# A change to a kernel

A Trainium2 kernel in raw Bass. Each change is traced through the code before it is run; then its result is given, and at the end why.

## The inputs

From the reference program:

~~~python
D_MODEL = 1024
BATCH = 1
SEQ = 256
DEPTH = 2
CTX_LEN = 256
GRID_W = 64
N_HEADS = 8
HEAD_DIM = 64
V_DIM = 2 * HEAD_DIM
QK_W = N_HEADS * 2 * HEAD_DIM
ATTN_WIDTH = N_HEADS * V_DIM
N_FGROUPS = 4
FGROUP_DIM = 128
FOURIER_WIDTH = N_FGROUPS * FGROUP_DIM
F_OFF = 2 * QK_W + ATTN_WIDTH
G_OFF = F_OFF + FOURIER_WIDTH
IN_WIDTH = G_OFF + 2 * D_MODEL
D_FF = 2816
AXIS_DIM = HEAD_DIM // 2
ROPE_BASE = 10000.0
Q_BLOCK = 128
N_MOD = 9
EPS = 1e-6
DEPTH_2 = 1
HEAD_DIM_A = 64
WIDTH_A = D_MODEL // 2
N_HEADS_A = WIDTH_A // HEAD_DIM_A
HEAD_DIM_B = 64
WIDTH_B = D_MODEL // 2
N_HEADS_B = WIDTH_B // HEAD_DIM_B
CONV_K = 5
CHUNK = 64
N_DIR = 2
N_GROUPS = 4
EXPERTS_PER_GROUP = 8
N_EXPERTS = N_GROUPS * EXPERTS_PER_GROUP
TOP_K = 2
D_EXPERT = D_MODEL // 4
N_MOD_2 = 6
NEG_INF = -1e30
SPLIT_WIDTHS = (3 * WIDTH_A, WIDTH_A, 2 * N_DIR * N_HEADS_A,
                2 * WIDTH_B, WIDTH_B, WIDTH_B, 2 * N_DIR * N_HEADS_B, 2 * D_MODEL)
D_IN = sum(SPLIT_WIDTHS)
def setup_inputs(seed=0):
    out = dict(first_inputs(seed))
    for name, value in second_inputs(seed + 1).items():
        if name != "x":
            out[name + "_2"] = value
    return out
def setup_inputs(seed=0):
    import zlib
    import numpy as np
    out = dict(_drawn_inputs(seed))
    spreads = {}
    factors = {'b_mod': 3.855,
     'b_gate': 8.0,
     'lam_params': 3.078,
     'subln_g': 2.938,
     'ada_b_2': 4.746,
     'norm_mix_g_2': 8.0,
     'norm_ffn_g_2': 8.0,
     'gdn_norm_g_2': 8.0,
     'mlstm_i_bias_2': 64.0,
     'mlstm_f_bias_2': 3.054,
     'mlstm_norm_g_2': 64.0,
     'final_norm_g_2': 8.107}
    for name, (base, spread) in spreads.items():
        noise = np.random.default_rng([zlib.crc32(name.encode()), seed]).standard_normal(out[name].shape)
        drawn = base * np.exp(spread * noise) if base else spread * noise
        out[name] = __import__('jax').numpy.asarray(drawn.astype(out[name].dtype))
    for name, factor in factors.items():
        out[name] = (out[name] * factor).astype(out[name].dtype)
    return out
~~~

## The kernel

This version passes the check below. Parts that the changes do not touch are left out, as marked.

~~~python
import itertools
import math
from contextlib import ExitStack
import numpy as np
import concourse.bass as bass
from concourse import mybir
ALU = mybir.AluOpType
ACT = mybir.ActivationFunctionType
AX = mybir.AxisListType
F32 = mybir.dt.float32
F32R = mybir.dt.float32r
D = 1024
# ... lines 13 to 30 left out
C3 = {"tri": (0, 128), "iota": (128, 512), "pick": (640, 256), "g8": (896, 8), "g4": (904, 4), "jcol": (908, 4),
      "jrow": (912, 16), "erow": (928, 32), "pcol": (960, 1), "crow": (961, 7)}
# ... lines 33 to 106 left out
    def inc(self, *event, by=1):
        self.n += by
        if event:
            self.mark(*event)
        return self.sem, by
# ... lines 112 to 131 left out
def ffn_units(l, f):
    out = []
    for half in range(2):
        c = 0
        for m in (1, 1, 2, 2, 2, 2, 1) if (l, f, half) == (0, 0, 0) else (2, 2, 2, 2, 2, 1):
            load = ("fin", l, f, half * 11 + c, m)
            for q in range(m):
                for x in range(2):
                    out.append((("in", l, f, half, c + q, x), load, (q, x), (q, x) == (0, 0), (q, x) == (m - 1, 1)))
            c += m
        for j2 in range(4):
            load = ("fout", l, f, half, j2)
            for q in range(2):
                for part in range(2):
                    out.append((("out", l, f, half, 2 * j2 + q, part), load, (q, part), (q, part) == (0, 0),
                                (q, part) == (1, 1)))
    return out
def mix_units(l, kind):
    out = []
    if kind == "in":
        loads = [("win", l, c * 512, 512) for c in (2, 3, 0, 1)] + [("winv", l, 2048 + c * 512, 512) for c in range(2)] \
            + [("win", l, 3072, 512)]
        for load in loads:
            for q in range(4):
                out.append(((kind, l, len(out)), load, q, q == 0, q == 3))
        return out
    def unit(load, q, n):
        out.append(((kind, l, len(out)), load, q, q == 0, q == n - 1))
    for j in range(8):
        unit(("wgate", l, 1, j // 4), j % 4, 4)
        unit(("wfour", l), j, 8)
    for j in range(8):
        unit(("wgate", l, 0, j // 4), j % 4, 4)
        unit(("wattn", l, j // 4), j % 4, 4)
    for j in range(8):
        unit(("wo", l, j // 4), j % 4, 4)
    return out
GATE_F, FOUR, GATE_L, ATTN, LAST = [lambda j, o=o, d=d: o + d * j for o, d in ((0, 2), (1, 2), (16, 2), (17, 2), (32, 1))]
GATE_A, GATE_B = 4160, 5184
# ... lines 171 to 177 stand in the diff
def slots_of(p):
    kind, n = QUADS[p]
    return range(4 * n, 4 * n + 4) if kind == "first" else range(MAIN + 4 * n, MAIN + 4 * n + 4)
def expert_loads():
    out = []
    for g in range(FOURS // 2):
        quads = (2 * g, 2 * g + 1)
        out += [("eup", n, h) for h in range(2) for p in quads for n in slots_of(p)]
        out += [("edn", n, 0) for p in quads for n in slots_of(p)]
    return out
WIDTH = {"wmodk": 4096, "wmod": 4096, "ada": 4096, "fout": 2816, "win": 4096, "winv": 4096, "wgate": 4096, "wo": 4096, "wfour": 4096, "wattn": 4096,
         "win2": 4096, "gates2": 2048, "br2": 4096, "wout2": 4096, "router": 288}
def width(load):
    return 2048 * load[4] if load[0] == "fin" else WIDTH[load[0]]
def load_order():
    out = [("wmodk", ch) for ch in FIRST_CHUNKS[0:2]]
    def feeder(units, ahead):
        units = list(units)
        def get():
            while units and get.n < get.i + ahead + 1:
                u = units.pop(0)
                get.n += 1
                if u[3]:
                    out.append(u[1])
            get.i += 1
        get.i = get.n = 0
        return get
    def ffn(l, f):
        get = feeder(ffn_units(l, f), AHEAD["ffn"])
        mods = ModSteps(MODS[l, f])
        def fill(n):
            out.extend(load for load, c, q, first, last in mods.take(n) if first)
        for half in range(2):
            for p in range(11):
                get()
                if (l, f, half, p) == (0, 0, 0, 0):
                    out.insert(len(out) - 1, ("wmodk", FIRST_CHUNKS[2]))
                    out.append(("wmodk", FIRST_CHUNKS[3]))
# ... lines 216 to 240 left out
    out.append(("gates2",))
    out.extend(("win2", o, 512) for o in (512, 0, 1024, 1536, 2080, 2592, 3104, 3616, GATE_B, GATE_B + 512, GATE_A))
    out.extend([("br2", 0), ("win2", GATE_A + 512, 512), ("br2", 1), ("wout2", 0), ("wout2", 1)])
    out.append(("router",))
    return out
def interleave(gens, window, apart=0):
    gens, live, turns = iter(gens), [], apart
    while True:
        turns += 1
        while len(live) < window and (turns > apart or not live):
# ... lines 251 to 254 left out
            live.append(g)
# ... lines 256 to 264 left out
def program(nc, ws, cols_d, c0_d, c1_d, c2_d, c3_d, eup_d, edn_d, out_d, known):
    with ExitStack() as ctx:
# ... lines 267 to 286 left out
        unit_full = [tally(f"unit{i}_full") for i in range(UNITS)]
# ... lines 288 to 294 left out
        extra_full = [tally(f"extra{i}_full") for i in range(UNITS)]
        masks = tally("pool_masks")
        mirrored = tally("pool_mirrored")
        X = sb("X", [128, 8, 512])
# ... lines 299 to 301 left out
        BIG = sb("BIG", [128, 24576])
        CA = sb("CA", [128, 2048])
# ... lines 304 to 312 left out
        RS = sb("RS", [128, 512])
# ... lines 314 to 328 left out
        def big(n, *shape):
            a = BIG[:, off[0]:off[0] + n]
# ... lines 331 to 342 left out
        def over(name, word, shape):
            return nc.alloc_sbuf_tensor_at(name, shape, F32R, offset=arena + 4 * word)
        UH, UL = over("UH", 4096, [128, 8, 512]), over("UL", 8192, [128, 8, 512])
        HH, HL = over("HH", 12288, [128, 11, 512]), over("HL", 17920, [128, 11, 512])
        FS = [(over(f"fh{i}", o, [128, 1024]), over(f"fl{i}", o + 1024, [128, 1024]))
              for i, o in enumerate((23552, 25600, 0, 2048))]
        MGH, MGLA, MGLB = over("MGH", 16384, [128, 8, 512]), over("MGLA", 20480, [128, 6, 512]), over("MGLB", 27648, [128, 2, 512])
# ... lines 350 to 404 left out
        def low_parts(e, sp, new=None):
            for n in sp.to_make() if new is None else new:
# ... lines 407 to 409 left out
                e.tensor_tensor(lv, raw_tile(sp.units[n]), hv.bitcast(F32), ALU.subtract).then_inc(*low_done.inc("low", event))
# ... lines 411 to 419 left out
        cb_rows = [CA[:, 0:1024], CA[:, 1024:2048], BIG[:, 23552:24576]]
        sel = st[:, 58:60]
        mod_banks = {}
        Z = [BIG[:, 13824 + 512 * i:14336 + 512 * i] for i in range(4)]
        SCP = BIG[:, 10240:10496].rearrange("p (k c) -> p k c", c=32)
        first_squares = [BIG[:, 512 * k:512 * k + 512] for k in range(8)]
# ... lines 426 to 441 left out
        def dve_mods(e, mods, n, l, f):
            for load, c, q, first, last in mods.take(n):
# ... lines 444 to 452 left out
                if last:
# ... lines 454 to 460 left out
                    else:
                        v = M[:, load[1], :, 4 * ch:4 * ch + 4]
                        e.tensor_tensor(v, v, col(f"bmod{load[1]}", 4 * ch, 4).unsqueeze(1).to_broadcast([128, 2, 4]),
# ... lines 464 to 509 left out
        def act_begin(e):
# ... lines 511 to 518 left out
            for k in range(8):
                e.activation(first_squares[k], X[:, k, :], ACT.Square).then_inc(*act.inc("square", "load", k))
# ... lines 521 to 541 left out
        def dve_begin(e):
# ... lines 543 to 545 left out
            e.tensor_reduce(sel, ident.rearrange("p (g c) -> p c g", g=4)[:, 0:2, :], AX.X, ALU.add).then_inc(*dve.inc())
# ... lines 547 to 549 left out
        def dve_first_norm(e, name, segs, gain, scale, sp):
            def scaled(k):
# ... lines 552 to 556 left out
                e.tensor_tensor(u[:, :], X[:, k, :], NB[:, :], ALU.mult).then_inc(*dve.inc("scaled", name, k))
            def low(k):
# ... lines 559 to 571 left out
            for k in range(2):
                low_parts(e, sp, sp.next_one())
                low(k)
            low(2)
            low(3)
# ... lines 577 to 587 left out
            for k in range(4, 8):
                low(k)
        root, rinv = st[:, 48:52], st[:, 52:56]
        u_tiles = Ring([BIG[:, 8192 + 512 * i:8704 + 512 * i] for i in range(4)], book, known, "u tiles")
        def act_square(e, prev, k, T, gain=None, x=None):
            x = X[:, k, :] if x is None else x
            if k == 0:
                q = RS
# ... lines 596 to 607 left out
        def dve_square_sum(e, prev, k, T):
# ... lines 609 to 613 left out
            e.tensor_tensor(RS[:, 0:T], RS[:, 0:T], rot.of("square sum", prev, k)[:, 0:T], ALU.add).then_inc(
                *dve.inc("square sum", prev, k))
        def pe_stats(e, prev, T, nb_free):
# ... lines 617 to 619 left out
            for t in range(T // 128):
                e.matmul(NB[:, t:t + 1], RS[:, t * 128:t * 128 + 128], ones[:, 0:1], start=t == 0, stop=False,
# ... lines 622 to 627 left out
        def pe_means(e, prev, T, nb_free):
            e.wait_ge(*at("scaled", nb_free, 7))
            e.wait_ge(*at("square sum", prev, 6))
            e.matmul(NB[:, 0:T], ones, RS[:, 0:T], start=True, stop=False, skip_group_check=True)
# ... lines 632 to 640 left out
        def dve_gains(e, segs, gain, scale, ks=slice(0, 8)):
            nseg = len(segs)
            e.wait_ge(*dve.now())
            e.scalar_tensor_tensor(out=AB[:, 0:nseg, ks], in0=scale[:, :, ks], scalar=1.0,
                                   in1=gain[:, ks].unsqueeze(1).to_broadcast([128, nseg, ks.stop - ks.start]), op0=ALU.add,
                                   op1=ALU.mult).then_inc(*dve.inc())
        def act_square_half(e, prev, k, c):
# ... lines 648 to 657 left out
            e.activation(q[:, lo:hi], X[:, k, lo:hi], ACT.Square).then_inc(*act.inc("square", prev, k, c))
        def dve_square_sum_half(e, prev, held, k, c):
# ... lines 660 to 662 left out
            e.tensor_tensor(RS[:, lo:hi], RS[:, lo:hi], rot.of("square sum", prev, k)[:, lo:hi], ALU.add).then_inc(
# ... lines 664 to 666 left out
        def pe_means_first(e, prev, nb_free):
            e.wait_ge(*at("scaled", nb_free, 7))
            e.wait_ge(*at("square sum", prev, 6, 0))
            e.matmul(NB[:, 0:256], ones, RS[:, 0:256], start=True, stop=False, skip_group_check=True)
# ... lines 671 to 673 left out
        def pe_means_second(e, prev, held, name):
# ... lines 675 to 678 left out
            e.matmul(b[:, 0:256], ones, RS[:, 256:512], start=True, stop=False, skip_group_check=True)
# ... lines 680 to 694 left out
        def unsplit(k, lo, hi):
            return BIG[:, 4096 + 512 * k + lo:4096 + 512 * k + hi]
# ... lines 697 to 701 left out
        def dve_scaled(e, name, c, k):
# ... lines 703 to 705 left out
            e.scalar_tensor_tensor(out=unsplit(k, lo, hi), in0=X[:, k, lo:hi], scalar=AB[:, c, k:k + 1], in1=norm_bank(name, c),
# ... lines 707 to 802 left out
        def pe_first_halves(e, name, first, means, between):
            def part(g, c, k):
                unit, wh, wl, b, old = first[g]
                lo, hi = BOTH[c]
                if (c, k) == (0, 0):
                    if old:
                        e.wait_ge(*at(*old))
                    e.wait_ge(*at("low", unit))
# ... lines 811 to 831 left out
        def dve_last_norm(e, name, gain):
            e.wait_ge(*at("spread", name))
            for k in range(8):
                i = e.scalar_tensor_tensor(out=XN[:, k, :], in0=XN[:, k, :], scalar=gain[:, k:k + 1], in1=RS[:, 0:256],
# ... lines 836 to 839 left out
        def pe_pair_means(e, name, prev):
# ... lines 841 to 843 left out
            e.matmul(NB[:, 256:512], ones, RS[:, 256:512], start=True, stop=False, skip_group_check=True)
            e.matmul(NB[:, 256:512], small, RS[:, 0:256], start=False, stop=False, skip_group_check=True)
# ... lines 846 to 851 left out
            e.matmul(NB[:, 0:256], ones, RS[:, 0:256], start=True, stop=False, skip_group_check=True)
            e.matmul(NB[:, 0:256], ones, last[:, 0:256], start=False, stop=True, skip_group_check=True).then_inc(
                *sums.inc("stats", prev))
        def act_norm_pair(e, name, prev, shift):
# ... lines 856 to 859 left out
            e.activation(RS[:, 256:512], NB[:, 256:512], ACT.Exp, scale=-0.5).then_inc(*act.inc("spread", name))
# ... lines 861 to 868 left out
        def dve_norm_pair(e, name, first_gain, gain, scale):
# ... lines 870 to 873 left out
            for k in range(8):
                e.tensor_tensor(U[:, k, 0:256], X[:, k, 0:256], RS[:, 256:512], ALU.mult).then_inc(*dve.inc("scaled", name, k))
        def dve_first_block_out(e, first_gain, i):
            if i == 0:
                e.wait_ge(*at("first spread", "nmix"))
            for k in (2 * i, 2 * i + 1):
                e.scalar_tensor_tensor(out=X[:, k, 0:256], in0=X[:, k, 0:256], scalar=first_gain[:, k:k + 1],
# ... lines 881 to 884 left out
        def dve_add_x(e, name, j, b, gate, segs):
            for c, (lo, hi) in enumerate(segs):
                i = e.scalar_tensor_tensor(out=X[:, j, lo:hi], in0=b[:, lo:hi], scalar=gate[:, c, j:j + 1],
                                           in1=X[:, j, lo:hi], op0=ALU.mult, op1=ALU.add)
                i.then_inc(*dve.inc())
            dve.mark("x", name, j)
        def dve_add_half(e, name, j, c, b, gate):
            lo, hi = BOTH[c]
            e.scalar_tensor_tensor(out=X[:, j, lo:hi], in0=b[:, 0:256], scalar=gate[:, c, j:j + 1], in1=X[:, j, lo:hi],
# ... lines 894 to 905 left out
        def pe_ffn(e, l, f, prev, segs, nb_free):
# ... lines 907 to 915 left out
            for p in range(2):
                for x in range(2):
                    first.append(sp.use() + psum.take("gated", name, 0, p, x))
            def first_products(g, k):
                unit, wh, wl, b, old = first[g]
                if k == 0:
                    if old:
                        e.wait_ge(*at(*old))
                    e.wait_ge(*at("low", unit))
# ... lines 925 to 953 left out
            for half in range(2):
                for p in range(0 if half else 2, 11):
                    for x in range(2):
# ... lines 957 to 960 left out
                        e.wait_ge(*at("low", unit))
# ... lines 962 to 966 left out
                for j in range(8 - len(held)):
# ... lines 968 to 970 left out
                    for part, (k0, k1) in enumerate(((0, 8), (8, 11))):
                        unit, wh, wl = sp.use()
                        e.wait_ge(*at("low", unit))
# ... lines 974 to 980 left out
                for c in range(2 if held else 0):
                    lo, hi = BOTH[c]
                    for j, uses in zip(held, parts):
# ... lines 984 to 986 left out
                        for (unit, wh, wl), (k0, k1) in zip(uses, ((0, 8), (8, 11))):
                            if not c:
                                e.wait_ge(*at("low", unit))
# ... lines 990 to 1038 left out
        def dve_ffn(e, l, f, prev, segs, add=None):
# ... lines 1040 to 1055 left out
            def low(half, p):
# ... lines 1057 to 1059 left out
            for half in range(2):
                for p in range(11):
# ... lines 1062 to 1069 left out
                    if p:
                        low(half, p - 1)
                    dve_mods(e, mods, MOD_IN, l, f)
                low(half, 10)
# ... lines 1074 to 1091 left out
        qT = BIG[:, 8192:12288].rearrange("p (h t) -> p h t", t=512)
        kT = BIG[:, 12288:16384].rearrange("p (h t) -> p h t", t=512)
        fT = BIG[:, 16384:18432].rearrange("p (h t) -> p h t", t=512)
        Vt = [U[:, 2 * i:2 * i + 2, :].rearrange("p a b -> p (a b)") for i in (2, 3)] + [BIG[:, 18432:19456], BIG[:, 23552:24576]]
        PA = [BIG[:, 19456 + 512 * i:19968 + 512 * i] for i in range(8)]
        aT = [U[:, 2 * i:2 * i + 2, :].rearrange("p a (b c) -> p (a b) c", c=256) for i in range(2)]
        cos, sin = CA[:, 128:384], CA[:, 384:640]
        frT = [acc[0], acc[1], RS, CA[:, 0:512]]
        FH = over("FH", 20480, [128, 4, 512])
        FL = [nc.alloc_sbuf_tensor_at(f"FL{g}", [128, 512], F32R, offset=o)
              for g, o in enumerate((acc_at, acc_at + 2048, rs_at, arena + 4 * 28672))]
        AL = over("AL", 12288, [128, 8, 512])
        AH_LOW = over("AHL", 2048, [128, 4, 512])
        AH = [AH_LOW[:, k, :] for k in range(4)] + [over(f"AH{k}", 28672 + 512 * (k - 3), [128, 512])[:, :] for k in range(4, 7)] \
            + [FL[0][:, :]]
        SIDE = BIG[:, 12288:16384].rearrange("p (j t) -> p j t", t=512)
        G0, F0 = 16384, 18432
        GATE_LEAD = [(over("gh", G0, [128, 1024]), over("gl", G0 + 1024, [128, 1024])),
                     (over("f0h", F0, [128, 512]), over("f0l", F0 + 512, [128, 512]))]
# ... lines 1111 to 1130 left out
        def pe_mixer(e, l, prev, nb_free):
# ... lines 1132 to 1135 left out
            def tiles(out, n, xh, xl):
                unit, wh, wl = sp.use()
                e.wait_ge(*at("low", unit))
# ... lines 1139 to 1157 left out
            for c in range(2):
                bs = [psum.take("v", l, c, tt) for tt in range(4)]
                for q in range(4):
                    unit, wh, wl = sp.use()
                    e.wait_ge(*at("low", unit))
# ... lines 1163 to 1251 left out
            def branch(b, xh, xl, done):
                unit, wh, wl = sp.use()
                e.wait_ge(*at("low", unit))
# ... lines 1255 to 1260 left out
            for j in range(8):
# ... lines 1262 to 1272 left out
                branch(b, [FH[:, k, :] for k in range(4)], FL, None if j else "fr low")
# ... lines 1274 to 1289 left out
            for j in range(8 - len(held)):
# ... lines 1291 to 1294 left out
                e.wait_ge(*at("low", uses[0]))
# ... lines 1296 to 1299 left out
            for j, uses in last:
# ... lines 1301 to 1303 left out
                e.wait_ge(*at("low", uses[0]))
# ... lines 1305 to 1459 left out
        def pool_mirror(e, l):
            frT = [acc[0], acc[1], RS, CA[:, 0:512]]
# ... lines 1462 to 1469 left out
        def dve_mixer(e, l, prev, add):
# ... lines 1471 to 1510 left out
            for n, (h, s) in enumerate(jobs):
# ... lines 1512 to 1515 left out
                for qb in range(2):
                    z = 16 + (n % 2) * 16 + qb * 8
                    for c in range(2):
                        e.wait_ge(*at("score", l, n, qb, c))
                        e.tensor_reduce(st[:, z + c:z + c + 1], psum.of("p", l, n, qb, c)[:, 0:nk], AX.X, ALU.min).then_inc(
# ... lines 1521 to 1531 left out
            for g in range(4):
                e.wait_ge(*at("fr high", l, g))
                e.tensor_tensor(FL[g][:, 0:T], frT[g][:, 0:T], FH[:, g, 0:T].bitcast(F32), ALU.subtract).then_inc(
                    *dve.inc("fr low", l, g))
# ... lines 1536 to 1605 left out
        wT = X[:, :, 256:512]
        z_raw = X[:, 0:4, 256:512]
        qg = U[:, :, 256:512]
        blocks = BIG[:, uv_at:uv_at + 1024]
        system = BIG[:, uv_at + 1024:uv_at + 2048]
        terms = [BIG[:, uv_at + 2048 + 256 * i:uv_at + 2304 + 256 * i] for i in range(2)]
        expo_tiles = [BIG[:, uv_at + 2560 + 512 * i:uv_at + 3072 + 512 * i] for i in range(3)]
# ... lines 1613 to 1616 left out
        NEGR, CROSSR = over("NEGR", 28672 + 648, [128, 256]), over("CROSSR", 28672 + 904, [128, 256])
        IDR, ROWR = over("IDR", 28672 + 1160, [128, 128]), over("ROWR", 28672 + 1288, [128, 64])
# ... lines 1619 to 1622 left out
        def row_tile(i):
            return BIG[:, inv_at + 256 * i:inv_at + 256 * i + 256]
        XR, NX, SF, G, GC, BC, LK, LNK, LNQ, CR, AR, EA = [row_tile(i) for i in range(12)]
        vtok_at = 3072
        RHB, RHC, RHA, RHE = [over(n, 4096 + vtok_at + o, [128, 256])
                              for n, o in (("RHB", 512), ("RHC", 768), ("RHA", 1536), ("RHE", 1792))]
        RB = [BIG[0:64, inv_at + 256 * i:inv_at + 256 * i + 256] for i in range(9)] + [RS[0:64, 0:256], RS[0:64, 256:512]]
        MP = RB[10]
        RH4, RH5, RH7 = [over(f"RH{i}", 4096 + inv_at + o, [128, 256]) for i, o in ((4, 3328), (5, 3584), (7, 3840))]
        PICKA, PICKB = over("PICKA", 4096 + inv_at, [128, 1024]), over("PICKB", 4096 + uv_at, [128, 1024])
        SB = BIG[:, cross_at:cross_at + 4096].rearrange("p (s x) -> p s x", s=4)
        hbT = BIG[:, inv_at + 2304:inv_at + 3328].rearrange("p (f t) -> p f t", t=256)
        qb, kb, zs = zf, kf, qf
        og = BIG[:, 23552:24576].rearrange("p (f t) -> p f t", t=256)
        ym = BIG[:, uv_at + 2048:uv_at + 4096].rearrange("p (k t) -> p k t", t=256)
        gb = X[:, :, 256:512]
# ... lines 1639 to 1696 left out
        def dve_conv(e, tag, n):
# ... lines 1698 to 1702 left out
            for i in range(1, 5):
                before = dve.now()
                yield
                e.wait_ge(*before)
# ... lines 1707 to 1770 left out
        def mask_all(e, out, mask, dirs):
            m = mask[:, 0:256].rearrange("p (d i) -> p d i", d=2)
            if dirs is None:
                m = m[:, 0:1, :].unsqueeze(1).to_broadcast([128, 2, 2, 128])
            else:
                m = m.unsqueeze(2).to_broadcast([128, 2, 2, 128])
# ... lines 1777 to 1788 left out
        def act_pick(e, tag, pick):
            for dr in range(2):
                e.copy(pick[:, 512 * dr:512 * dr + 512].rearrange("p (h x) -> p h x", x=64),
                       CA[:, 512 + 32 * dr:520 + 32 * dr].unsqueeze(2).to_broadcast([128, 8, 64])).then_inc(*act.inc("pick", tag, dr))
# ... lines 1793 to 1945 left out
        def dve_blocks(e, h):
# ... lines 1947 to 1950 left out
            for g in range(4):
                p = slice(32 * g, 32 * g + 32)
                e.tensor_tensor(to[p], b[p, 0:256].rearrange("p (t i) -> p t i", t=2)[:, :, p].unsqueeze(1).to_broadcast([32, 2, 2, 32]),
# ... lines 1954 to 1956 left out
        def dve_invert(e):
# ... lines 1958 to 1961 left out
            for m in range(31):
                n = 31 - m
                t = terms[m % 2][:, 0:n * (m + 1)].rearrange("p (y x) -> p y x", x=m + 1)
                before = dve.now()
                yield
                e.wait_ge(*before)
                e.tensor_tensor(t, s[:, m + 1:32, m:m + 1].to_broadcast([128, n, m + 1]),
                                v[:, m:m + 1, 0:m + 1].to_broadcast([128, n, m + 1]), ALU.mult).then_inc(*dve.inc())
                before = dve.now()
                yield
                e.wait_ge(*before)
# ... lines 1973 to 2020 left out
        def dve_chunks(e, h):
            b = psum.of("products", h)
            e.wait_ge(*at("products sum", h))
            for x, (tag, to) in enumerate((("cross", CROSS), ("intra", intra))):
                e.wait_ge(*at(tag + " decay", h))
                e.tensor_tensor(to[:, h, :].rearrange("p (d i) -> p d i", d=2),
                                b[:, 256 * x:256 * x + 256].unsqueeze(1).to_broadcast([128, 2, 256]),
# ... lines 2028 to 2032 left out
        def dve_rhs(e, h):
# ... lines 2034 to 2036 left out
            for x, (src, o) in enumerate(((vtok, 64), (ktok, 0))):
                to = halves_of(r)[:, :, x, :].rearrange("p (d t) e -> p d t e", d=2)
                by = CTE[:, :, o + h:o + h + 33:32].rearrange("p t d -> p d t").unsqueeze(3).to_broadcast([128, 2, 2, 64])
                e.tensor_tensor(to, src[:, :, h * 64:h * 64 + 64].unsqueeze(1).to_broadcast([128, 2, 2, 64]), by, ALU.mult).then_inc(
# ... lines 2041 to 2141 left out
        def dve_kend(e, tag, s, by):
# ... lines 2143 to 2145 left out
            for dr in range(2):
                n, tt, pb = chunk_of(s, dr)
                e.tensor_tensor(kd[pb, :].rearrange("p (h e) -> p h e", e=64), ktok[pb, tt, :].rearrange("p (h e) -> p h e", e=64),
                                by[pb, tt, 32 * dr:32 * dr + 8].unsqueeze(2).to_broadcast([64, 8, 64]), ALU.mult).then_inc(
# ... lines 2150 to 2278 left out
        def act_gate_a(e, j):
            e.wait_ge(*at("gate a proj", j))
            e.activation(ym[:, j, :], psum.of("gate a", j)[:, 0:256], ACT.Sigmoid).then_inc(*act.inc("gate a", j))
        def dve_gate_a(e, j):
            e.wait_ge(*at("gate a", j))
            e.wait_ge(*at("branch proj", 0, j))
            e.tensor_tensor(ym[:, j, :], psum.of("branch", 0, j)[:, 0:256], ym[:, j, :], ALU.mult).then_inc(*dve.inc("branch", 0, j))
# ... lines 2286 to 2289 left out
        def dve_gates_b(e):
# ... lines 2291 to 2317 left out
            def mb(o, p=slice(0, 64)):
                return MP[p, o:o + 4].unsqueeze(2).to_broadcast([p.stop - p.start, 4, 64])
# ... lines 2320 to 2718 left out
        def dve_mlstm(e):
# ... lines 2720 to 2725 left out
            for h in range(8):
# ... lines 2727 to 2729 left out
                e.tensor_tensor(intra[:, h, :].rearrange("p (d i) -> p d i", d=2),
                                psum.of("intra b", h)[:, 0:256].unsqueeze(1).to_broadcast([128, 2, 256]),
# ... lines 2732 to 2787 left out
        row_logits = RS[0:36, 256:512]
        token_root = st[:, 60:62]
        ffn_shift = m2[:, 3]
        YH, YL = over("YH", 4096 + 12288, [128, 8, 256]), over("YL", 4096 + 14336, [128, 8, 256])
        out_sets = [tuple(over(f"{name}{i}", 4096 + o + 1024 * x, [128, 8, 128]) for x, name in enumerate(("oh", "ol")))
# ... lines 2793 to 2801 left out
        def dve_out_low(e, j):
            h, l = out_sets[j % 2]
            e.wait_ge(*at("high", ("out 2", j)))
            e.tensor_tensor(l[:, :, :], out_weights(j), h[:, :, :].bitcast(F32), ALU.subtract).then_inc(
                *low_done.inc("low", ("out 2", j)))
            if j % 4 == 3:
                low_done.mark("slot free", ("wout2", j // 4))
        def pe_merge(e):
# ... lines 2810 to 2812 left out
            def out(j, ks):
                h, l = out_sets[j % 2]
                if ks[0] == 0:
# ... lines 2816 to 2818 left out
                    e.wait_ge(*at("low", ("out 2", j)))
                    out.bank = b
                for k in ks:
                    if j == 0:
                        e.wait_ge(*at("ym low", k))
# ... lines 2824 to 2875 left out
            token_sums(RS, ss, True)
# ... lines 2877 to 2884 left out
        def act_merge(e):
            act_log_exp(e)
            for j in range(8):
                e.wait_ge(*at("merged 2", j))
                e.copy(YH[:, j, :], ym[:, j, :]).then_inc(*hi_done.inc("ym high", j))
# ... lines 2890 to 2898 left out
        def dve_merge(e):
            dve_gains(e, LAT, col("nffn"), m2[:, 4])
            def low(k):
                e.wait_ge(*at("ym high", k))
                e.tensor_tensor(YL[:, k, :], ym[:, k, :], YH[:, k, :].bitcast(F32), ALU.subtract).then_inc(*low_done.inc("ym low", k))
            for j in range(8):
                e.wait_ge(*at("branch proj", 1, j))
                e.tensor_tensor(gb[:, j, :], psum.of("branch", 1, j)[:, 0:256], gb[:, j, :], ALU.mult).then_inc(
                    *dve.inc("branch", 1, j))
                e.wait_ge(*dve.now())
                e.tensor_tensor(ym[:, j, :], ym[:, j, :], gb[:, j, :], ALU.add).then_inc(*dve.inc("merged 2", j))
                if j:
                    low(j - 1)
                if j in (5, 7):
                    dve_out_low(e, j // 6)
            low(7)
            e.wait_ge(*at("loaded", ("router",)))
            e.tensor_tensor(router_terms, router_w, ffn_shift[:, 0, :].unsqueeze(2).to_broadcast([128, 8, 36]), ALU.mult).then_inc(
                *dve.inc())
            e.wait_ge(*dve.now())
            e.tensor_reduce(router_sum.unsqueeze(2), router_terms.rearrange("p k n -> p n k"), AX.X, ALU.add).then_inc(
                *dve.inc("router terms"))
            e.tensor_tensor(router_w, router_w, AB[:, 0, :].unsqueeze(2).to_broadcast([128, 8, 36]), ALU.mult).then_inc(
                *dve.inc("router gains"))
            for j in range(8):
                if j > 1:
                    dve_square_sum(e, "mix2", j - 1, 256)
                if j == 3:
                    e.wait_ge(*at("router shift sums"))
                    e.tensor_copy(router_shift, tail_psum.of("router shift")[:, 0:36]).then_inc(*dve.inc("router shift"))
                if j == 7:
                    e.wait_ge(*at("router rows"))
                    e.tensor_copy(row_logits, NB[0:36, 0:256]).then_inc(*dve.inc("logit rows"))
                e.wait_ge(*at("out 2", j))
                dve_new_x(e, "mix2", j, tail_psum.of("x", "mix2", j)[:, 0:256], m2[:, 2], X[:, j, 0:256])
                if j < 6:
# ... lines 2935 to 2941 stand in the diff
        tri, iota = CA[:, 0:128], CA[:, 128:640]
        own = CA[:, 640:896].rearrange("p (a e) -> p a e", e=32)
        g8, g4, jcol, jrow = CA[:, 896:904], CA[:, 904:908], CA[:, 908:912], CA[:, 912:928]
        erow, pcol, crow = CA[:, 928:960], CA[:, 960:961], CA[:, 961:968]
        off[0] = 0
        def small(*shape):
            n = math.prod(shape)
            a = ACC[:, off[0]:off[0] + n]
            off[0] += n
            if len(shape) == 2:
                a = a.rearrange("p (a b) -> p a b", b=shape[1])
            elif len(shape) == 3:
                a = a.rearrange("p (a b c) -> p a b c", b=shape[1], c=shape[2])
            return a
        logit = small(2, 36)
        t4, gs, ex4 = small(2, 4), small(2, 4), small(2, 4)
        t32 = small(2, 4, 8)
        ing, t8, o1, o2, rest, wsum = (small(2, 8) for _ in range(6))
        m1, m2_, v1, v2, pg, ex, w1, w2 = (small(2, 1) for _ in range(8))
        picks, cmb, posn, pm, beyond, place = (small(2, 32) for _ in range(6))
        count, extra, upto, before = (small(32) for _ in range(4))
        ca, cb = small(2, 1), small(2, 1)
        theirs = small(4, 32)
# ... lines 2965 to 2972 stand in the diff
        up_psum = Ring([ps_tiles[4], ps_tiles[5]], book, known, "up psum")
        work_psum = Ring([ps_tiles[6], NB], book, known, "work psum")
        act_rot = Ring(rot_tiles, book, known, "act rot")
        eloads = expert_loads()
        last = [(len(loads) + i) % SLOTS for i in range(SLOTS)]
        wr_half = [(wr[last[i]][:, UNIT * h:UNIT * h + UNIT], ("slot free", loads[i - 4])) for i in range(4) for h in range(2)]
        wr_half[2], wr_half[4] = [(wr_half[2 * c + 2][0], ("low", ("out 2", 4 * c + 1))) for c in range(2)]
        places = [(wr[last[3]][:, UNIT:2 * UNIT], ("slot free", loads[-5]))]
        places += [(BIG[:, o:o + UNIT], ("mlstm out", 3)) for o in (0, 2048, 4096, 6144, 10240)]
        places.append((U[:, 4:8, :].rearrange("p a b -> p (a b)"), ("mlstm out", 3)))
        places += wr_half[0:2]
        places.append((BIG[:, 16384:16384 + UNIT], ("branch proj", 1, 7)))
# ... lines 2985 to 2997 stand in the diff
            place_of[load], free_with[load] = free.pop(0)
            if place_of[load] not in once:
                free.append((place_of[load], ("slot free", load)))
        issue_order = sorted(range(len(eloads)), key=lambda i: (late.get(i, i), i in late))
        def up_weights(n, h, k):
            t = places[place_of["eup", n, h]][0]
            return t.rearrange("p (k f) -> p k f", k=4)[:, k, :]
        def down_weights(n, q, h):
            t = places[place_of["edn", n, 0]][0]
            return t.rearrange("p (h q d) -> p h q d", h=2, q=2)[:, h, q, :]
        def sp_expert_loads(e):
            for i in issue_order:
                load = eloads[i]
                kind, n, h = load
                if n >= MAIN:
                    continue
                e.wait_ge(*at(*free_with[load]))
                m = place_of[load]
                src = eup_d[128 * n:128 * n + 128, UNIT * h:UNIT * h + UNIT] if kind == "eup" else edn_d[128 * n:128 * n + 128, :]
                to = places[m][0]
                if kind == "edn" and n in slots_of(FOURS - 1):
                    to, src = (to[:, 0:4, :], src[:, 0:4, :]) if len(to.shape) == 3 else (to[:, 0:1024], src[:, 0:1024])
                e.dma_start(to, src).then_inc(*unit_full[m].inc("loaded", load, by=16))
            for n in slots_of(FOURS - 1):
                m = place_of["edn", n, 0]
                to, src = places[m][0], edn_d[128 * n:128 * n + 128, 1024:2048]
                if len(to.shape) == 3:
                    to, src = to[:, 4:8, :], src.rearrange("p (a b) -> p a b", b=256)
                else:
                    to = to[:, 1024:2048]
                e.dma_start(to, src).then_inc(*half_full[n % 4].inc("loaded", ("edn", n, 1), by=16))
        def pool_expert_loads(e):
            e.wait_ge(*at("extra experts"))
            for load in eloads:
                kind, n, h = load
                if n < MAIN:
                    continue
# ... lines 3035 to 3037 left out
                e.indirect_dma_start(places[place_of[load]][0], None, src,
# ... lines 3039 to 3041 left out
        def step(e, i):
            i.then_inc(*dve.inc())
            e.wait_ge(*dve.now())
        def over_t(x, n):
            return x.unsqueeze(1).to_broadcast([128, 2, n])
        def dve_first_max(e, dst, src, m, names, n, tmp, tm):
            step(e, e.tensor_reduce(m, src, AX.X, ALU.max))
            step(e, e.tensor_tensor(tmp, src, m.to_broadcast([128, 2, n]), ALU.is_equal))
            step(e, e.tensor_tensor(tmp, tmp, over_t(names, n), ALU.mult))
            step(e, e.tensor_reduce(tm, tmp, AX.X, ALU.max))
            step(e, e.tensor_tensor(dst, over_t(names, n), tm.to_broadcast([128, 2, n]), ALU.is_equal))
        def by_group(x):
            return x.unsqueeze(2).to_broadcast([128, 2, 4, 8])
        def of_group(x):
            return x.unsqueeze(3).to_broadcast([128, 2, 4, 8])
        def groups(x):
            return x.rearrange("p t (g i) -> p t g i", g=4)
        def row_place(p, tt):
            return PM[:, p // 2 % 2, tt, 128 * (p % 2):128 * (p % 2) + 128]
# ... lines 3061 to 3067 left out
        def dve_beyond_rows(e, n):
            p = QUADS.index(("beyond", n))
            for tt in range(2):
                mask = RS[:, 256 + 128 * tt:384 + 128 * tt]
                step(e, e.tensor_scalar(mask, iota[:, 128 * n:128 * n + 128], ca[:, tt, :], None, ALU.is_equal))
# ... lines 3073 to 3075 left out
        def dve_slot_rows(e, n):
            p = QUADS.index(("first", n))
            for tt in range(2):
                e.tensor_tensor(row_place(p, tt).rearrange("p (a i) -> p a i", i=32),
                                iota[:, 0:32].unsqueeze(1).to_broadcast([128, 4, 32]),
                                pm[:, tt, 4 * n:4 * n + 4].unsqueeze(2).to_broadcast([128, 4, 32]), ALU.is_equal).then_inc(*dve.inc())
        def dve_pick_weights(e):
            e.wait_ge(*at("runner up exp"))
            step(e, e.tensor_reduce(pg, ex4, AX.X, ALU.add))
            step(e, e.reciprocal(pg, pg))
            step(e, e.tensor_scalar(w1, ex, 1.0, None, ALU.add))
            step(e, e.reciprocal(w1, w1))
            step(e, e.tensor_tensor(w1, w1, pg, ALU.mult))
            step(e, e.tensor_tensor(w2, w1, ex, ALU.mult))
            e.tensor_tensor(wsum, o1, w1.to_broadcast([128, 2, 8]), ALU.mult).then_inc(*dve.inc())
            step(e, e.tensor_tensor(t8, o2, w2.to_broadcast([128, 2, 8]), ALU.mult))
            step(e, e.tensor_tensor(wsum, wsum, t8, ALU.add))
            e.tensor_tensor(groups(cmb), by_group(wsum), of_group(gs), ALU.mult).then_inc(*dve.inc("combine"))
        def dve_router(e):
# ... lines 3095 to 3098 left out
            for tt in range(2):
                e.scalar_tensor_tensor(out=logit[:, tt, :], in0=b[:, 64 * tt:64 * tt + 36], scalar=token_root[:, tt:tt + 1],
                                       in1=router_shift, op0=ALU.mult, op1=ALU.add).then_inc(*dve.inc())
            dve.mark("router")
            e.wait_ge(*dve.now())
            g = logit[:, :, 0:4]
            dve_first_max(e, gs, g, m1, g4, 4, t4, m2_)
            e.tensor_tensor(t4, g, m1.to_broadcast([128, 2, 4]), ALU.subtract).then_inc(*dve.inc("group exponents"))
            step(e, e.tensor_tensor(t32, groups(logit[:, :, 4:36]), of_group(gs), ALU.mult))
            step(e, e.tensor_reduce(ing, t32.rearrange("p t g i -> p t i g"), AX.X, ALU.add))
            dve_first_max(e, o1, ing, v1, g8, 8, t8, m2_)
            step(e, e.scalar_tensor_tensor(out=rest, in0=o1, scalar=-3.0e38, in1=ing, op0=ALU.mult, op1=ALU.add))
            dve_first_max(e, o2, rest, v2, g8, 8, t8, m2_)
            e.tensor_tensor(ex, v2, v1, ALU.subtract).then_inc(*dve.inc("runner up"))
            step(e, e.tensor_tensor(t8, o1, o2, ALU.add))
            e.tensor_tensor(groups(picks), by_group(t8), of_group(gs), ALU.mult).then_inc(*dve.inc("picks"))
            e.wait_ge(*dve.now())
            def token_lows(xs):
                for x in xs:
                    e.wait_ge(*at("by token", x))
                    e.scalar_tensor_tensor(out=UTL[:, x, :], in0=xt_bank[x][:, :], scalar=token_root[:, x // 2:x // 2 + 1],
                                           in1=UTH[:, x, :].bitcast(F32), op0=ALU.mult, op1=ALU.subtract).then_inc(
                                               *dve.inc("by token low", x))
            token_lows((0, 2))
            e.wait_ge(*at("place sums"))
            step(e, e.scalar_tensor_tensor(out=pm, in0=ps_tiles[5][:, 0:64].rearrange("p (t n) -> p t n", t=2), scalar=1.0, in1=picks,
                                           op0=ALU.add, op1=ALU.mult))
            dve_group_rows(e, 0)
            token_lows((1, 3))
            e.tensor_copy(posn, ps_tiles[5][:, 0:64].rearrange("p (t n) -> p t n", t=2)).then_inc(*dve.inc("positions"))
            e.wait_ge(*at("count sums"))
            step(e, e.tensor_copy(count, ps_tiles[5][:, 0:32]))
            dve.mark("places")
            dve_pick_weights(e)
            dve_slot_weights(e, 0)
            step(e, e.tensor_tensor(more, count.unsqueeze(2).to_broadcast([128, 32, 7]), crow.unsqueeze(1).to_broadcast([128, 32, 7]),
                                    ALU.is_gt))
# ... lines 3136 to 3148 stand in the diff
            e.tensor_copy(extra_ids[:, 32:48], ids).then_inc(*dve.inc("extra experts"))
            e.tensor_tensor(theirs, before.unsqueeze(1).to_broadcast([128, 4, 32]), jcol.unsqueeze(2).to_broadcast([128, 4, 32]),
                            ALU.is_le).then_inc(*dve.inc())
            step(e, e.tensor_tensor(t128, upto.unsqueeze(1).to_broadcast([128, 4, 32]),
                                    jcol.unsqueeze(2).to_broadcast([128, 4, 32]), ALU.is_gt))
            e.tensor_tensor(theirs, theirs, t128, ALU.mult).then_inc(*dve.inc())
            step(e, e.scalar_tensor_tensor(out=beyond, in0=posn, scalar=32.0, in1=picks, op0=ALU.is_ge, op1=ALU.mult))
            step(e, e.scalar_tensor_tensor(out=place, in0=over_t(before, 32), scalar=32.0, in1=posn, op0=ALU.mult, op1=ALU.add))
            step(e, e.scalar_tensor_tensor(out=place, in0=place, scalar=-31.0, in1=beyond, op0=ALU.add, op1=ALU.mult))
            e.tensor_reduce(ca, place, AX.X, ALU.max).then_inc(*dve.inc())
            step(e, e.tensor_reduce(cb, place, AX.X, ALU.add))
            step(e, e.tensor_tensor(cb, cb, ca, ALU.subtract))
            dve_group_rows(e, 1)
        def act_router(e):
            e.wait_ge(*at("stats", "mix2"))
            e.activation(st[:, 58:60], tail_psum.of("token sums")[:, 0:2], ACT.Ln, scale=1.0 / D, bias=eps[:, :]).then_inc(*act.inc())
            e.wait_ge(*act.now())
            e.activation(token_root, st[:, 58:60], ACT.Exp, scale=-0.5).then_inc(*act.inc("token roots"))
            e.wait_ge(*act.now())
            for x in (0, 2, 1, 3):
                e.wait_ge(*at("x turned", x))
                e.activation(UTH[:, x, :], xt_bank[x][:, :], ACT.Identity, scale=token_root[:, x // 2:x // 2 + 1]).then_inc(
                    *act.inc("by token", x))
            e.wait_ge(*at("group exponents"))
            e.activation(ex4, t4, ACT.Exp).then_inc(*act.inc())
            e.wait_ge(*at("runner up"))
            e.activation(ex, ex, ACT.Exp).then_inc(*act.inc("runner up exp"))
        def pe_router(e):
            b = ps_tiles[5]
            e.wait_ge(*at("picks"))
            e.matmul(b[:, 0:64], tri, picks.rearrange("p t n -> p (t n)"), start=True, stop=False, skip_group_check=True)
            e.matmul(b[:, 32:64], ones, picks[:, 0, :], start=False, stop=True, skip_group_check=True).then_inc(
                *sums.inc("place sums"))
        def pe_counts(e):
            c = ps_tiles[5]
            e.wait_ge(*at("positions"))
            e.matmul(c[:, 0:32], ones, picks[:, 0, :], start=True, stop=False, skip_group_check=True)
# ... lines 3186 to 3189 left out
        def pe_collect(e, g, n):
# ... lines 3191 to 3195 left out
            if g == 0 and n % 2 == 0:
                e.wait_ge(*at("by token low", 2 + n // 2))
            for k in (2 * n, 2 * n + 1):
                o = 256 * (k % 2)
                for tt in range(2):
                    for part in (UTL, UTH):
                        i = e.matmul(b[:, o:o + 256], part[:, 2 * tt + k // 4, (k % 4) * 128:(k % 4) * 128 + 128],
                                     PM[:, g % 2, tt, :], start=tt == 0 and part is UTL, stop=tt == 1 and part is UTH,
# ... lines 3204 to 3229 left out
        def dve_slot_weights(e, g):
# ... lines 3231 to 3238 left out
            step(e, e.tensor_reduce(cw[:, 2 * g:2 * g + 2].unsqueeze(2), t64, AX.X, ALU.add))
# ... lines 3240 to 3265 left out
        def pe_down(e, p, hs=(0, 1)):
# ... lines 3267 to 3269 left out
            for h in hs:
                b, old = work_psum.take("out low", p, h)
# ... lines 3272 to 3282 left out
        def pe_return(e, p, js=range(8)):
            e.wait_ge(*at("turned out", p))
            for j in js:
                if j % 4 == 0:
                    e.wait_ge(*at("out low", p, j // 4))
# ... lines 3288 to 3296 left out
        def pe_experts(e):
# ... lines 3298 to 3300 left out
            for g in range(FOURS // 2):
                a, b = 2 * g, 2 * g + 1
                pe_up(e, a, 0)
                if g == 0:
                    e.wait_ge(*at("places"))
# ... lines 3306 to 3347 left out
        def act_out(e, n, hs=range(2)):
            for h in hs:
# ... lines 3350 to 3352 left out
                e.copy(OH[:, 512 * h:512 * h + 512], work_psum.of("out low", n, h)[:, :]).then_inc(*act.inc("out high", n, h))
# ... lines 3354 to 3374 left out
        squares = [(BIG[:, 8192 + 256 * j:8448 + 256 * j]) for j in range(8)]
# ... lines 3376 to 3384 left out
        def act_last_root(e):
# ... lines 3386 to 3388 left out
            e.activation(RS[:, 0:256], root_bank[:, 0:256], ACT.Exp, scale=-0.5).then_inc(*act.inc("spread", "fin2"))
# ... lines 3390 to 3394 left out
        def dve_out(e, n, hs=range(2)):
            for h in hs:
                b = work_psum.of("out low", n, h)
                e.wait_ge(*at("out high", n, h))
                e.tensor_tensor(OL[:, 512 * h:512 * h + 512], b[:, :], OH[:, 512 * h:512 * h + 512].bitcast(F32),
                                ALU.subtract).then_inc(*dve.inc("out low", n, h))
# ... lines 3401 to 3422 left out
        def _(e):
# ... lines 3424 to 3426 left out
            for n, load in enumerate(loads):
                if n == 0:
                    e.dma_start(X[:, :, :].rearrange("p a b -> p (a b)"), ws[0:128 * 4096].rearrange("(p w) -> p w", p=128)).then_inc(
# ... lines 3430 to 3548 left out
def columns(I):
# ... lines 3550 to 3577 left out
    low = [zero, zero, rows(I["mlstm_f_bias_2"][0]), -one]
    put("rows", np.concatenate([np.concatenate(top, axis=1), np.concatenate(low, axis=1)], axis=0))
    return o
WORDS = 110923776 - 32 * 128 * 6144
def kernel(**inputs):
    import concourse.bacc as _bacc
    from concourse.bass_utils import run_bass_kernel_spmd as _run
    I = {k: np.asarray(v) for k, v in inputs.items()}
# ... lines 3586 to 3608 left out
~~~

## The check

Each version is built for the chip and then run in the instruction-level simulator with its race detector on. The run must end, and the outputs must be finite and agree with the reference within bounds. A version can fail by a data race, a semaphore race, a deadlock, NaN or inf, wrong values, a read of memory that it has not written, or a refusal by the build. The simulator fills memory that was never written with NaN and refuses most reads of bytes that still belong to an earlier tile. The race detector takes semaphore waits and drains, with what follows from them, as order. Queue order serves between TensorE's matmuls and transposes, except in the row-tile case below; on another engine it does not order a compute instruction's write after an earlier compute instruction's read, whatever the distance. It also counts as data races, when nothing orders them, two engines on one PSUM bank and 32-partition quadrant, reads included; two matmuls from different row tiles of one tiling mode into one bank and quadrant; and two Pool instructions in which different Q7 cores both read or both write the same 16 partitions, the cores being counted from each operand's start partition. A wait on an engine's compute instruction covers its earlier compute instructions. Most reads of SBUF or PSUM bytes last written under another tensor's name are refused, padding included.

## Change 1, to the kernel above

~~~diff
--- before.py
+++ after.py
@@ -171,7 +171,7 @@
 BLOCK = 32
 MAIN = 32
 UNIT = 2048
-UNITS = 20
+UNITS = 21
 QUADS = [("first", 0), ("first", 1), ("first", 2), ("beyond", 0), ("first", 3), ("beyond", 1), ("first", 4), ("beyond", 2),
          ("first", 5), ("beyond", 3), ("first", 6), ("first", 7)]
 FOURS = len(QUADS)
@@ -2935,7 +2935,7 @@
                     dve_out_low(e, j + 2)
         XG = [BIG[:, 8192 + 2048 * i:10240 + 2048 * i].rearrange("p (k n) -> p k n", k=8) for i in range(2)]
         UTH, UTL = over("UTH", 4096 + 12288, [128, 4, 512]), over("UTL", 4096 + 14336, [128, 4, 512])
-        PM = over("PM", 4096 + 20480, [128, 2, 2, 256])
+        PM = over("PM", 28672 + 976, [128, 2, 2, 256])
         actT = [BIG[:, 21504 + 256 * i:21760 + 256 * i].rearrange("p (k n) -> p k n", k=2) for i in range(2)]
         PT = [over(f"PT{i}", 4096 + 22016 + 256 * i, [128, 256]) for i in range(2)]
         OH, OL = over("OH", 4096 + 22528, [128, 1024]), over("OL", 4096 + 23552, [128, 1024])
@@ -2965,8 +2965,8 @@
         cw = small(FOURS)
         ids = small(16)
         assert off[0] <= 960, off[0]
-        t512, u512 = [BIG[:, o:o + 512].rearrange("p (j e) -> p j e", e=32) for o in (23552, 24064)]
-        more = BIG[:, 23552:23776].rearrange("p (e j) -> p e j", j=7)
+        t256, u256 = [RS[:, o:o + 256].rearrange("p (j e) -> p j e", e=32) for o in (0, 256)]
+        more = RS[:, 0:224].rearrange("p (e j) -> p e j", j=7)
         t128 = RS[:, 0:128].rearrange("p (a e) -> p a e", e=32)
         t64 = RS[:, 128:192].rearrange("p (a e) -> p a e", e=32)
         acc_bank = [ps_tiles[i] for i in range(4)]
@@ -2985,13 +2985,14 @@
         places.append((X[:, 0:4, :].rearrange("p a b -> p (a b)"), ("x", "mix2", 3)))
         places.append((ROT[:, :], ("stats", "mix2")))
         places += wr_half[2:5]
-        places.append((BIG[:, 21504:21504 + UNIT], ("ym low", 7)))
+        places.append((BIG[:, 20480:20480 + UNIT], ("ym low", 7)))
         places += wr_half[5:7]
         places.append((X[:, 4:8, :].rearrange("p a b -> p (a b)"), ("x", "mix2", 7)))
         places.append((BIG[:, 18432:18432 + UNIT], ("out 2", 7)))
+        places.insert(18, (BIG[:, 22528:22528 + UNIT], ("ym low", 7)))
         assert len(places) == UNITS
-        once = (5, 11, 15)
-        late = {15: 12, 10: 13, 19: 16, 11: 18, 17: 18.5}
+        once = (5, 11, 15, 18)
+        late = {15: 12, 18: 12.5, 10: 13, 20: 16, 19: 17.5, 11: 18, 17: 18.5}
         place_of, free_with = {}, {}
         free = [(m, place[1]) for m, place in enumerate(places)]
         for load in eloads:
@@ -3136,13 +3137,15 @@
             step(e, e.tensor_reduce(extra.unsqueeze(2), more, AX.X, ALU.add))
             step(e, e.tensor_tensor_scan(upto, extra, extra, 0.0, ALU.add, ALU.bypass))
             step(e, e.tensor_tensor(before, upto, extra, ALU.subtract))
-            e.tensor_tensor(t512, before.unsqueeze(1).to_broadcast([128, 16, 32]), jrow.unsqueeze(2).to_broadcast([128, 16, 32]),
-                            ALU.is_le).then_inc(*dve.inc())
-            step(e, e.tensor_tensor(u512, upto.unsqueeze(1).to_broadcast([128, 16, 32]),
-                                    jrow.unsqueeze(2).to_broadcast([128, 16, 32]), ALU.is_gt))
-            step(e, e.tensor_tensor(t512, t512, u512, ALU.mult))
-            step(e, e.tensor_tensor(t512, t512, erow.unsqueeze(1).to_broadcast([128, 16, 32]), ALU.mult))
-            step(e, e.tensor_reduce(ids.unsqueeze(2), t512, AX.X, ALU.add))
+            for i in range(2):
+                j = slice(8 * i, 8 * i + 8)
+                e.tensor_tensor(t256, before.unsqueeze(1).to_broadcast([128, 8, 32]), jrow[:, j].unsqueeze(2).to_broadcast([128, 8, 32]),
+                                ALU.is_le).then_inc(*dve.inc())
+                step(e, e.tensor_tensor(u256, upto.unsqueeze(1).to_broadcast([128, 8, 32]),
+                                        jrow[:, j].unsqueeze(2).to_broadcast([128, 8, 32]), ALU.is_gt))
+                step(e, e.tensor_tensor(t256, t256, u256, ALU.mult))
+                step(e, e.tensor_tensor(t256, t256, erow.unsqueeze(1).to_broadcast([128, 8, 32]), ALU.mult))
+                step(e, e.tensor_reduce(ids[:, j].unsqueeze(2), t256, AX.X, ALU.add))
             step(e, e.tensor_scalar(ids, ids, pcol, None, ALU.add))
             e.tensor_scalar(extra_ids[:, 0:16], ids, 2.0, None, ALU.mult).then_inc(*dve.inc())
             e.tensor_scalar(extra_ids[:, 16:32], ids, 2.0, 1.0, ALU.mult, ALU.add).then_inc(*dve.inc())
~~~

### Trace

1. The hunks in order.
   - `UNITS` 20→21 adds one `unit20_full` and one `extra20_full` tally.
   - `PM` moves from BIG 20480..21504 to arena word 28672+976.
   - `t512`/`u512`/`more` leave BIG 23552..24576; `t256`/`u256`/`more` lie in RS.
   - Place 15 moves from BIG 21504..23552 to 20480..22528.
   - A new place 18 is BIG 22528..24576. X[4:8] becomes place 19 and BIG 18432 becomes place 20; `once` and `late` follow.
   - The id computation becomes two trips of eight rows.

2. `UNITS`. The list counts 1 + 5 + 1 + 2 + 1 + 1 + 1 + 3 + 1 + 2 + 1 + 1 = 20 places, and the insert makes 21, so the assert holds. The added tallies are two semaphores. The total cannot be formed from the printed lines, and the growth is small against 256.

3. Where does `PM` land? U takes words 0..4096 of the arena and BIG takes 4096..28672, so CA begins at 28672. NEGR at +648 agrees with this. `PM` has 2·2·256 = 1024 words, CA 976..2000, inside 2048. C3 ends at crow, 961+7 = 968, so tri, iota, own and crow stay clear. The DVE writes go through `row_place`, which returns a view of `PM[...]` by name, and `pe_collect` reads the same name. IDR at +1160 and ROWR at +1288 lie beneath it. Their last readers are in left-out lines, so a conflict there is not shown.

4. Does RS serve as scratch? `more` is RS 0..224, after `dve_slot_weights(0)`, whose reduction over `t64` (RS 128..192) is a `step` and is waited for. `row_logits` (RS 256..512) feeds a TensorE product before the logits exist. DVE passed that point before its first `logit` write, and "by token" progress also follows the root chain. `u256` therefore overwrites finished data.

5. The id loop. Trip i=0: `t256` is written, then `u256` follows with a `step`, whose wait on `dve.now()` covers both. Multiply, multiply and reduce into `ids[:, 0:8]` are all steps. Trip i=1: the previous reduce is waited for before `t256` is rewritten, `jrow[:, 8:16]` is used, and `ids[:, 8:16]` is filled. Shapes are [128, 8, 32] throughout. Afterwards `t128` (RS 0..128) is written only after the waited reduce. The values equal those of the sixteen-row form.

6. Place assignment. `expert_loads` for g=0 gives eup h=0 for n=0..7 (loads 0..7), eup h=1 for n=0..7 (loads 8..15), and then edn 0..7 (loads 16..23). `free.pop(0)` gives load i place i for i < 21. Place 15 holds eup(7,1). Place 18 holds edn(2). edn(3) goes to X[4:8] and edn(4) to BIG 18432. edn(5) reuses place 0 after its slot is free. The `late` keys sort 15, 18, 10 around 12..13, and the later ones 20, 19, 11, 17 follow. The `late` numbers only set the issue order.

7. Place 15 at 20480..22528 against `actT` (21504..22016) and PT (22016..22528). The old place 15 held the same eup(7,1) and overlapped both as well, at its k=0 and k=1 slices. The new overlap is at k=2 and k=3. Whether the first writes of actT and PT follow the whole of the second quad's up product rests on left-out lines in `pe_experts`. Overlap with OH is gone from this place.

8. Place 18 at 22528..24576 against OH (22528..23552) and OL (23552..24576). `once` bars a second load there, so the question is only the first one, edn(2). It is a down weight of quad 0, which is `QUADS[0]` = slots 0..3. `down_weights` views the tile as `(h q d)` with h=2, q=2, so d=512. The h=0 weights lie in 22528..23552 and the h=1 weights in 23552..24576.

9. Does writing OH hurt? `act_out(0, h=0)` copies `work_psum.of("out low", 0, 0)` to OH[0:512], 22528..23040. It needs the finished h=0 product, which has read all h=0 weights. For h=1 it writes 23040..23552, again h=0 weights. OH is safe.

10. Does writing OL hurt? `dve_out(0, h=0)` waits `at("out high", n, h)`, that is ("out high", 0, 0), and writes OL[0:512] = 23552..24064. Those words are edn(2)'s weights for h=1, q=0. `pe_down` runs `for h in hs` with a separate `work_psum.take("out low", p, h)`, so the h=1 products read those words after the h=0 bank is finished. The chain h=0 product → "out high" 0,0 → OL write does not include the h=1 product. The two ring banks, `ps_tiles[6]` and NB, let both halves be in progress. The engines are independent under the Trainium skill's overview page, so nothing printed orders the OL write after TensorE's read.

11. Could another wait close it? Lines 3350-3352 of `act_out` and the DVE order before `dve_out` are left out. If DVE first copied a TensorE transpose issued after the down product, that wait would cover h=1. No printed line shows it. The passing version had edn(2) in X[4:8], disjoint from OL, so it needed no such wait.

12. Place 18's entry gate is ("ym low", 7). `dve_merge` reaches it after waiting ("branch proj", 1, 7), so readers of `og` (23552..24576) have finished. The DVE scratch that used 23552 is now in RS. The positions of `router_terms` and `out_sets` are left out.

13. Weighing. The RS scratch, the id loop, the indices and the PM extent close. The strongest fault is the DVE write of OL[0:512] for quad 0 against TensorE's h=1 read of edn(2) in place 18. It gives a data race unless a left-out wait covers it. The forecast is a race report, with real room for a covering wait.

Verdict before the run: it fails with a data race (chance of passing: 48 in 100).

### Result

The version failed with a data race.

~~~text
RaceCondition: Single-core race (core 0)
WRITE(OL_103) without proper synchronization with prior op READ(BIG) which is PE instruction #12200, but this WRITE is only synchronized with PE instructions through #12197.
Prior Instruction I-14678 :  PE Matmult out=[dt.float32@ps6_set+32768:[[512, 32], [1, 512]]] in=[dt.float32@BIG_set+23552:[[24576, 128], [1, 512]], dt.float32@BIG_set+21568:[[24576, 128], [1, 32]]] start_tensor_calc=True stop_tensor_calc=False tile_size=(128, 32) tile_position=(0, 64) 
Current Instruction I-24440 : DVE TensorTensor wait:S[act_results]>=1082 out=[dt.float32r@OL_103_set:[[1024, 128], [1, 512]]] in=[dt.float32@nb_set:[[512, 128], [1, 512]], dt.float32@OH_102_set:[[1024, 128], [1, 512]]] op=AluOpType.subtract  update:S[dve_results]++1
~~~

## Trying a fix

Step 10 found this fault: I-24440 writes OL_103 from NB after act_results 1082, which covers PE only through #12197, while #12200 reads BIG 23552, the h=1 weights of edn(2). The quad 0 write needs ("out high", 0, 1), whose copy follows that product.

~~~diff
--- before.py
+++ after.py
@@ -3399,5 +3399,5 @@
             for h in hs:
                 b = work_psum.of("out low", n, h)
-                e.wait_ge(*at("out high", n, h))
+                e.wait_ge(*at("out high", n, h if n else 1))
                 e.tensor_tensor(OL[:, 512 * h:512 * h + 512], b[:, :], OH[:, 512 * h:512 * h + 512].bitcast(F32),
                                 ALU.subtract).then_inc(*dve.inc("out low", n, h))
~~~

The ACT copy of the finished h=1 bank orders all reads of edn(2) before either OL half is written, and place 18 is used once. The new risk is a deadlock, if the h=1 product or its ACT copy needs DVE work queued behind this wait. TensorE had already reached #12200 before the OL write, which speaks against that. The unseen order on ACT, and later overlaps of PT or PM, keep some doubt. Chance of passing: 80 in 100.

The patched version passed the check.

The run confirms that the patch cures the fault and that its added wait makes no deadlock in the simulator; the patched version was not run on a chip. That the ACT copy waits for the whole h=1 product rests on left-out lines of `act_out`; the passed check agrees with it. The move of place 18 is kept whole. Given up is the chance for DVE to write `OL[0:512]` of quad 0 while ACT still copies the h=1 bank, slightly more order than the end of the h=1 product alone. The other hunks were not tested alone.

## Why change 1 failed

The deciding rule is that no wait orders the DVE write after the TensorE read, and it comes from the message. Before the change `edn(2)` lay in `X[:, 4:8, :]`, apart from `OL`, so the wait for `("out high", n, h)` was enough. The Trainium skill's overview calls unsynchronised access to the same memory a real hazard, so a chip could multiply by overwritten weights; not run.

The trace in hindsight. The forecast was right, and step 10 decided it; the message shows the same words and the same missing wait. The slot arithmetic of step 6 recounts correctly: load 18 to place 18. The doubt in step 11, whether a left-out wait covers h=1, is settled by "only synchronized with PE instructions through #12197". Steps 3, 7 and 12 left points to unprinted lines, while step 4 closed the RS scratch outright; the patched version keeps the moved `PM`, the RS scratch and both weight tiles, at 20480 and at 22528, and no race was reported there. Step 3 names only `IDR` and `ROWR` beneath the new `PM`; `CROSSR`, at +904 to +1160, also overlaps its first words.

To carry over. When a weight buffer is laid over an output staging tile written in halves, work out which half of the product reads each word, and check that the staging write is ordered, by a wait or by what follows from one, after that half's last read and not only after the half it copies.
